# A change to a kernel

A Trainium2 kernel in raw Bass. Each change is traced through the code before it is run; then its result is given, and at the end why.

## The inputs

From the reference program:

~~~python
D_MODEL = 1024
BATCH = 1
SEQ = 1024
DEPTH = 2
GRID_W = 64
CTX_LEN = 256
D_MIX = 1024
HEAD_DIM = 64
EPS = 1e-6
A_GROUPS = 4
A_WIDTH = A_GROUPS * HEAD_DIM
CHUNK = 128
B_HEADS = 8
B_KV_HEADS = 2
B_GROUP = B_HEADS // B_KV_HEADS
B_WIDTH = B_HEADS * HEAD_DIM
B_KV_WIDTH = B_KV_HEADS * HEAD_DIM
Q_BLOCK = 128
ATTN_SCALE = HEAD_DIM ** -0.5
ROPE_THETA = 10000.0
HALF_ROT = HEAD_DIM // 2
ROPE_FREQS = HALF_ROT // 2
C_HEADS = 4
C_WIDTH = C_HEADS * HEAD_DIM
M_CHUNK = 128
F_BIAS_LO = 3.0
F_BIAS_HI = 6.0
SPLIT_SIZES = (A_WIDTH, A_WIDTH, A_WIDTH,
               B_WIDTH, B_KV_WIDTH, B_KV_WIDTH, B_WIDTH,
               C_WIDTH, C_WIDTH, C_WIDTH, C_WIDTH, C_WIDTH, 4 * C_HEADS)
D_IN = 3 * A_WIDTH + 2 * B_WIDTH + 2 * B_KV_WIDTH + 5 * C_WIDTH + 4 * C_HEADS
DEPTH_2 = 1
GLA_HEADS = 4
GLA_DK = 128
GLA_DV = 256
GLA_RANK = 16
GLA_TAU = 16.0
GLA_CHUNK = 64
GLA_QK = GLA_HEADS * GLA_DK
GLA_V = GLA_HEADS * GLA_DV
RET_HEADS = 4
RET_DK = 128
RET_DV = 256
def setup_inputs(seed=0):
    out = dict(first_inputs(seed))
    for name, value in second_inputs(seed + 1).items():
        if name != "x":
            out[name + "_2"] = value
    return out
def setup_inputs(seed=0):
    import zlib
    import numpy as np
    out = dict(_drawn_inputs(seed))
    spreads = {}
    factors = {'b_s': 8.0,
     'g_q': 8.0,
     'g_k': 8.0,
     'g_head': 5.52,
     'b_router_group_2': 3.547,
     'b_router_expert_2': 3.763}
    for name, (base, spread) in spreads.items():
        noise = np.random.default_rng([zlib.crc32(name.encode()), seed]).standard_normal(out[name].shape)
        drawn = base * np.exp(spread * noise) if base else spread * noise
        out[name] = __import__('jax').numpy.asarray(drawn.astype(out[name].dtype))
    for name, factor in factors.items():
        out[name] = (out[name] * factor).astype(out[name].dtype)
    return out
~~~

## The kernel

This version passes the check below. Parts that the changes do not touch are left out, as marked.

~~~python
from contextlib import ExitStack
import numpy as np
import concourse.bass as bass
from concourse import mybir
F32 = mybir.dt.float32
I32 = mybir.dt.int32
U32 = mybir.dt.uint32
ALU = mybir.AluOpType
ACT = mybir.ActivationFunctionType
AX = mybir.AxisListType.X
NC_T = 2
NL_T = 8
NT = NC_T + NL_T
# ... lines 14 to 24 left out
        self.sem, self.step, self.n, self.at, self.counted = sem, step, 0, {}, False
    def by(self, *key):
        self.n += self.step
        assert self.at.setdefault(key, self.n) == self.n, key
        return self.sem, self.step
    def of(self, *key):
        return self.sem, (self.at[key] if self.counted else self.at.get(key, 1))
# ... lines 32 to 38 left out
    def seq(self, e, ins):
        self.n += 1
        ins.then_inc(self.sem, 1)
        e.wait_ge(self.sem, self.n)
# ... lines 43 to 56 left out
def mm(e, out, pairs):
    n = len(pairs)
    for i, (l, r) in enumerate(pairs):
        ins = e.matmul(out, l, r, start=(i == 0), stop=(i == n - 1))
# ... lines 61 to 63 left out
        ins = e.transpose(o, i, idn)
# ... lines 65 to 71 left out
        self.arena, self.at = arena, 0
# ... lines 73 to 87 left out
    before = None
# ... lines 89 to 92 left out
        before = u
    next(before, None)
    next(before, None)
def program(nc, I, out):
    with ExitStack() as ctx:
# ... lines 98 to 106 left out
        def signal(name, step=1):
# ... lines 108 to 116 left out
        P = [psum[:, i, :] for i in range(8)]
        def a_log1p(e, dst, src):
            ao.seq(e, e.activation(dst, src, ACT.Abs))
            ao.seq(e, e.activation(dst, dst, ACT.Exp, scale=-1.0))
# ... lines 121 to 123 left out
        vo, ao, go = own("vector_step"), own("scalar_step"), own("gpsimd_step")
        met = {n: signal(n + "_met") for n in ("pe", "v", "a", "g")}
        def meet(e, who, stage):
            e.drain().then_inc(*met[who].by(stage))
            for n in met:
                if n != who:
                    e.wait_ge(*met[n].of(stage))
        def all_met(e, stage):
            for n in met:
                e.wait_ge(*met[n].of(stage))
        al = Arena(arena)
# ... lines 135 to 139 left out
        MODs, MOD2 = [al(24, 2), al(24, 2)], al(48, 2)
        cvec, ctmp = al(2, 8, 2), al(8, 2)
        fold = al(2)
# ... lines 143 to 152 stand in the diff
        wseq += [(n, g) for g in range(2) for n in ("bg", "bgm")]
        wseq += [(n, h) for h in range(4) for n in ("ret", "rg")]
        wseq += [(n, g) for g in range(2) for n in ("br", "brm")]
        wseq += [("out2", 0), ("out2", 1)]
        wseq += [("gu", n) for n in range(NB)]
        wat = {name: n % 3 for n, name in enumerate(wseq)}
# ... lines 159 to 161 left out
        def load_w(e, name, src, cols, freed=None):
            if freed is not None:
                e.wait_ge(*freed)
            e.dma_start(weight(name, cols), src).then_inc(*w_in_[wat[name]].by(name))
        def w_ready(name):
            return w_in_[wat[name]].of(name)
        proj, turned, prod = signal("pe_projected"), signal("pe_turned"), signal("pe_multiplied")
        acop, aexp, arst = signal("a_copied"), signal("a_exponentials"), signal("a_rstd")
        vsta, vcop, vmul = signal("v_statistics"), signal("v_copied"), signal("v_products")
        gmul = signal("g_products")
        const_in, stage_in = landed("constants_landed"), landed("stage_constants_landed")
        qk_in = landed("rotation_and_gains_landed")
        rows_in = [landed(f"rows_landed{t}") for t in range(NT)]
# ... lines 175 to 189 left out
        def sp_setup(e):
# ... lines 191 to 196 left out
            load_w(e, ("ada", 0, 0), I["w_ada"][0][0], 512)
            load_w(e, ("ada", 0, 1), I["w_ada"][0][1], 512)
            load_w(e, ("ada", 0, 2), I["w_ada"][0][2], 512)
# ... lines 200 to 219 left out
                e.activation(ctmp, cvec[:, i], ACT.Exp, scale=-1.0).then_inc(*aexp.by("silu", i))
        def a_inv_root(e, s_, n):
            ao.seq(e, e.activation(s_, s_, ACT.Ln, bias=eps, scale=1.0 / n))
# ... lines 223 to 228 stand in the diff
            e.tensor_copy(pad[:, :, 0:2], cvec[:, 0 if n < 2 else 1]).then_inc(*gmul.by("pad", n))
# ... lines 230 to 236 stand in the diff
                                   start=(s == 0), stop=(s == 1))
# ... lines 238 to 245 stand in the diff
            for j in range(4):
                ins = e.matmul(bank[:, 2 * j:2 * j + 2], mrow[:, j, :], fold, start=True, stop=True)
            ins.then_inc(*turned.by("ada", n, g))
        def v_ada_mod(e, n, g, bank):
            dst = (MODs[0], MODs[1], MOD2)[n]
            e.wait_ge(*turned.of("ada", n, g))
            e.tensor_tensor(dst[:, 4 * g:4 * g + 4, :], bank[:, 0:8].rearrange("p (j v) -> p j v", v=2),
                            bc(badd[n][:, 4 * g:4 * g + 4], 2), ALU.add).then_inc(*vmul.by("ada", n, g))
        al.at = top
# ... lines 255 to 260 stand in the diff
            if l == 0:
                return I["ctx"][tile(t), :] if t < NC_T else I["x"][tile(t - NC_T), :]
# ... lines 263 to 284 stand in the diff
            return (MODs[0], MODs[1], MOD2)[l]
        def a_norm_out(e, l, t, b):
            xT, v = xnT if l < 2 else xnT_2, 1 if t < NC_T else 0
            e.wait_ge(*vmul.of("am", l))
            e.wait_ge(*turned.of("norm", l, t, 0))
            for j in range(4):
                ins = e.activation(xT[:, j, tile(t)], b[:, tile(j)], ACT.Identity,
                                   bias=mod_of(l)[:, j, v:v + 1], scale=AM[:, j, v:v + 1])
            ins.then_inc(*acop.by("norm", l, t))
        def v_norm_out(e, l, t, b):
            xT, v = xnT if l < 2 else xnT_2, 1 if t < NC_T else 0
            e.wait_ge(*vmul.of("am", l))
            e.wait_ge(*turned.of("norm", l, t, 1))
            for j in range(4, 8):
# ... lines 299 to 336 stand in the diff
        t1a, t2a, t3a, t4a, sta = al(2, 512), al(2, 512), al(2, 256), al(2, 256), al(2, 16)
        def tiles_of(l):
            return list(range(0 if l < DEPTH - 1 else NC_T, NT))
# ... lines 340 to 352 stand in the diff
        def pe_gm_tile(e, l, t):
            w0, w1 = weight(("in", l, 0), 512), weight(("in", l, 1), 512)
            full = t in tiles_of(l)
            c0 = 0 if full else 256
# ... lines 357 to 367 stand in the diff
                   ).then_inc(*proj.by("gm0", l, t))
        def pe_gm(e, l):
            if l == 0:
                pe_gm_tile(e, l, 0)
            for p in range(NT // 2 + 1):
# ... lines 373 to 381 left out
                if p:
                    if p == 1:
                        e.wait_ge(*stage_in.of("gm", l))
                    for t in gm_pair(l, p - 1):
# ... lines 386 to 388 left out
                            e.wait_ge(*vmul.of("gmb", l, t - 2))
                        for g in range(4):
                            ins = e.matmul(P[4 + t % 2][:, g * 64:(g + 1) * 64], wsT[:, g, :],
# ... lines 392 to 398 stand in the diff
                if p:
                    ts = gm_pair(l, p - 1)
                    for t in ts:
# ... lines 402 to 410 left out
                    for t in ts:
                        v_ = sta[:, t % 2, 4:8]
                        e.wait_ge(*vsta.of("gm", l, t))
                        a_inv_root(e, v_, 64).then_inc(*arst.by("gm", l, t))
# ... lines 415 to 417 left out
                if p < NT // 2:
                    for t in (2 * p, 2 * p + 1):
                        e.wait_ge(*proj.of("gm1", l, t))
                        e.activation(KV[:, t, :], P[t % 2][:, 256:512], ACT.Copy).then_inc(*acop.by("kv", l, t))
                        if t in tiles_of(l):
                            if t - 4 in tiles_of(l):
                                e.wait_ge(*vmul.of("gmy", l, t - 4))
# ... lines 425 to 430 stand in the diff
            x_ = vu[:, t % 4, :]
            v4 = x_[:, 0:256].rearrange("p (g d) -> p g d", g=4)
            t1, t2, t3, t4, st = t1a[:, t % 2, :], t2a[:, t % 2, :], t3a[:, t % 2, :], t4a[:, t % 2, :], sta[:, t % 2, :]
# ... lines 434 to 462 left out
            e.wait_ge(*m)
            e.tensor_reduce(st[:, 4:8], q4, AX, ALU.add).then_inc(*vsta.by("gm", l, t))
            yield
            e.wait_ge(*arst.of("gm", l, t))
            e.tensor_tensor(v4, v4, bc(st[:, 4:8], 64), ALU.mult).then_inc(*vmul.by("gmn", l, t))
            yield
            e.wait_ge(*aexp.of("gmz", l, t))
            v_logsig(e, t4, zb[:, t % 4, :], t4).then_inc(*vsta.by("gmzlog", l, t))
            yield
            e.wait_ge(*aexp.of("gmzs", l, t))
            m = vo.did(e.tensor_tensor(t4, t4, zb[:, t % 4, :], ALU.mult))
            yield
            e.wait_ge(*m)
            m = vo.did(e.tensor_tensor(t4, t4, x_[:, 256:512], ALU.mult))
            yield
            e.wait_ge(*prod.of("gm", l, t))
            e.wait_ge(*stage_in.of("gm", l))
            e.tensor_tensor(q4, P[4 + t % 2][:, 0:256].rearrange("p (g d) -> p g d", g=4), bc(bsT, 64), ALU.add
                            ).then_inc(*vmul.by("gmb", l, t))
            yield
            e.wait_ge(*m)
# ... lines 484 to 490 stand in the diff
        mark = al.at
        rope, gqk = al(NL_T, 128), al(2, 64)
        qs, t1b, t2b, kds, stb = al(4, 512), al(2, 512), al(2, 512), al(4, 2, 128), al(2, 16)
        t1g, t2g = al(2, 512), al(2, 512)
        def sp_qk(e, l):
            load_w(e, ("in", l, 3), I["w_in"][3][l], 512, proj.of("gm0", l, NT - 1))
            load_w(e, ("in", l, 5), I["w_in"][5][l], 512, proj.of("gm1", l, NT - 1))
# ... lines 498 to 535 left out
        def a_qk(e, l):
            def norm(t, kind):
                n, x_, y_, z_, st = qk_parts(t, kind)
                e.wait_ge(*vsta.of("qk", l, t, kind))
                a_inv_root(e, st, 64).then_inc(*arst.by("qk", l, t, kind))
            for p in range(NT // 2 + 1):
# ... lines 542 to 559 left out
                if p < NT // 2:
                    if p == 0:
                        for t in ts:
                            norm(t, "k")
                    for t in gm_pair(l, p):
                        norm(t, "q")
                    units = a_gate(e, l, p)
                    next(units, None)
                    if p + 1 < NT // 2:
                        for t in (2 * p + 2, 2 * p + 3):
                            norm(t, "k")
# ... lines 571 to 596 left out
        def v_qk(e, l):
            e.wait_ge(*qk_in.of("qk", l))
            def part(t, kind):
# ... lines 600 to 605 left out
                e.wait_ge(*arst.of("qk", l, t, kind))
# ... lines 607 to 659 left out
        def v_gate(e, l, p):
            for t in gm_pair(l, p):
# ... lines 662 to 665 left out
                e.tensor_tensor(Y[:, t, 256:768], P[6], t1, ALU.mult).then_inc(*vmul.by("gate", l, t, 0))
# ... lines 667 to 670 left out
                e.tensor_tensor(Y[:, t, 768:1024], P[7][:, 256:512], t2[:, 0:256], ALU.mult
                                ).then_inc(*vmul.by("gate", l, t, 1))
                yield
        al.at = mark
        Pm, PT, sts = al(2, 2 * T), al(2 * T), al(4, 8)
        Of, pad1 = al(2, 128), al(8, 32)
        mrow1 = KV[:, 0:4, 0:128]
        S5 = psum[:, 0:5, :].rearrange("p b n -> p (b n)")
        def att_units(l):
            return [(t, h) for t in tiles_of(l) for h in range(0, 8, 2)]
# ... lines 681 to 699 stand in the diff
            if att_tiles(l, u) == NT:
                return S5[:, r * T:(r + 1) * T]
            return P[3 * r][:, 0:NC_T * 128]
# ... lines 703 to 706 left out
        def pe_att(e, l):
            units = att_units(l)
            bank_free = [None, None]
            def take(i):
                if bank_free[i]:
                    e.wait_ge(*bank_free[i])
            def turn_P(u, g):
# ... lines 714 to 717 left out
                bank_free[g % 2] = copied_P(l, u, g)
            def turn_values(u):
# ... lines 720 to 722 left out
                bank_free[1] = vmul.of("att", l, u)
            for u in range(len(units) + 2):
# ... lines 725 to 736 left out
                if 0 < u <= len(units):
                    v = u - 1
                    t, h = units[v]
                    ng = att_tiles(l, v) // 2
                    e.wait_ge(*aexp.of("att", l, v, 1))
                    for g in range(min(2, ng)):
                        turn_P(v, g)
                    for g in range(ng):
                        e.wait_ge(*copied_P(l, v, g))
                        if g + 2 < ng:
                            turn_P(v, g + 2)
                        if g == max(0, ng - 2) and v:
# ... lines 749 to 751 left out
                        for j in range(2):
                            for r in range(2):
                                ins = e.matmul(P[7][64 * r:64 * r + 64, 0:128],
                                               KV[:, 2 * g + j, 128 + 64 * (h // 4):192 + 64 * (h // 4)],
                                               PT[:, tile(4 * g + 2 * j + r)], start=(g == 0 and j == 0),
                                               stop=(g == ng - 1 and j == 1))
                    ins.then_inc(*prod.by("values", l, v))
                if u == len(units) + 1:
                    turn_values(u - 2)
# ... lines 761 to 772 stand in the diff
                if u < len(units):
                    st = sts[:, u % 4, :]
                    e.wait_ge(*prod.of("scores", l, u, 0, 1024 if att_tiles(l, u) == NT else 256))
# ... lines 776 to 791 left out
                if u > 1:
# ... lines 793 to 797 left out
                    for r in range(2):
                        yv = Y[:, t, 256 + 64 * (h + r):320 + 64 * (h + r)]
                        ins = e.scalar_tensor_tensor(yv, P[6][:, 64 * r:64 * r + 64], st[:, 6 + r:7 + r], yv, ALU.mult, ALU.mult)
# ... lines 801 to 809 stand in the diff
                if u:
                    for g in range(min(3, att_tiles(l, u - 1) // 2)):
                        e.wait_ge(*turned.of("P", l, u - 1, g))
                        e.activation(PT[:, half(g)], P[5 + g % 2], ACT.Copy).then_inc(*acop.by("PT", l, u - 1, g))
                if u < len(units):
                    n, st = att_tiles(l, u) * 128, sts[:, u % 4, :]
                    if u > 1:
                        e.wait_ge(*turned.of("P", l, u - 2, att_tiles(l, u - 2) // 2 - 1))
                    for r in range(2):
                        e.wait_ge(*vsta.of("att", l, u, r))
                        e.activation(Pm[:, u % 2, r * n:(r + 1) * n], att_scores(l, u, r), ACT.Exp, bias=st[:, 2 + r:3 + r],
                                     scale=0.125, accum_out=st[:, 4 + r:5 + r]).then_inc(*aexp.by("att", l, u, r))
# ... lines 822 to 827 left out
        al.at = keep
# ... lines 829 to 834 left out
        al.at = top
# ... lines 836 to 839 left out
        def sp_ml(e, l):
# ... lines 841 to 844 left out
            load_w(e, ("out", l, 1), I["w_out"][l][1], 512, proj.of("ml4", l, NT - 1))
# ... lines 846 to 885 left out
        def a_ml(e, l):
# ... lines 887 to 902 left out
            for t in range(NT):
                e.wait_ge(*proj.of("ml4", l, t))
                e.activation(kc[:, t, :], P[t % 2][:, 0:256], ACT.Copy, scale=0.125).then_inc(*acop.by("mlk", l, t))
                if t == 0:
                    e.wait_ge(*vsta.of("lf", l))
                    ao.seq(e, e.activation(B, LF, ACT.Abs))
                    ao.seq(e, e.activation(B, B, ACT.Exp, scale=-1.0))
# ... lines 910 to 967 left out
        def sp_gates(e, l):
            all_met(e, ("ml", l))
# ... lines 970 to 1165 left out
        def a_step(e, l, d, n):
# ... lines 1167 to 1176 left out
            if full and second(d, n) is not None:
                s_ = scst[:, d, 4:8]
                e.wait_ge(*vsta.of("hn", l, d, n))
                a_inv_root(e, s_, 64).then_inc(*arst.by("hn", l, d, n))
        def g_step(e, l, d, n):
# ... lines 1182 to 1195 left out
            if full and second(d, n) is not None:
                H3 = HF[:, c, :].rearrange("p (h n) -> p h n", h=4)
                e.wait_ge(*arst.of("hn", l, d, n))
# ... lines 1199 to 1201 left out
                e.tensor_tensor(Y[:, c, 768:1024], HF[:, c, :], Y[:, c, 768:1024], ALU.mult).then_inc(*gmul.by("y", l, d, n))
# ... lines 1203 to 1210 left out
        al.at = top
        yT = al(8, T)
        al.at = keep
# ... lines 1214 to 1227 left out
        def sp_out(e, l):
            all_met(e, ("scan", l))
            ts = tiles_of(l)
            if l == DEPTH - 1:
                load_w(e, ("lr",), I["w_lr"], 32, proj.of("ml6", 1, NT - 1))
                for t in range(NC_T):
                    e.dma_start(Y[:, t, :], I["ctx2"][tile(t), :]).then_inc(*rows_in[t].by("ctx2"))
            else:
                load_w(e, ("in", l + 1, 0), I["w_in"][0][l + 1], 512, proj.of("ml6", l, NT - 1))
            for n, t in enumerate(ts):
# ... lines 1238 to 1242 left out
                e.dma_start(xr[:, i, :], rows(l, t)).then_inc(*rows_in[2 + i].by("res", l, t))
# ... lines 1244 to 1249 left out
            else:
                load_w(e, ("in", l + 1, 1), I["w_in"][1][l + 1], 512, proj.of("out", l, NT - 1, 0))
# ... lines 1252 to 1295 left out
        def pe_out(e, l):
            w = [weight(("out", l, g), 512) for g in range(2)]
            ts, us = tiles_of(l), normed(l)
            def y_turn(n):
                for h in range(2):
# ... lines 1301 to 1304 left out
                    turn(e, [(y_bank(n, h)[:, tile(j)], Y[:, ts[n], tile(4 * h + j)]) for j in range(4)], ident
# ... lines 1306 to 1322 left out
            for n in range(len(ts) + (3 if l == DEPTH - 1 else 1)):
# ... lines 1324 to 1337 left out
                for u in us[n] if n <= len(ts) else []:
                    e.wait_ge(*vmul.of("norm", l + 1, u))
# ... lines 1340 to 1344 left out
                    else:
                        e.wait_ge(*acop.of("norm", l + 1, before))
                        e.wait_ge(*vcop.of("norm", l + 1, before))
                    pe_norm_turn(e, l + 1, u, P[6], P[7])
# ... lines 1349 to 1352 left out
        def a_out(e, l):
# ... lines 1354 to 1359 left out
            def stats(key, t, src, s_):
                if summed:
                    e.wait_ge(*arst.of(*summed[-1]))
                summed.append((key + "s", l, t))
                e.activation(sqo, src, ACT.Square, accum_out=s_).then_inc(*arst.by(key + "s", l, t))
            def root(key, t, s_):
                e.wait_ge(*arst.of(key + "s", l, t))
                a_inv_root(e, s_, 1024).then_inc(*arst.by(key, l, t))
# ... lines 1368 to 1370 left out
            if l == DEPTH - 1:
                for u in range(NC_T):
                    e.wait_ge(*rows_in[u].of("ctx2"))
                    stats("nin", u, Y[:, u, :], sso[:, 1, u:u + 1])
                    root("nin", u, sso[:, 1, u:u + 1])
            for n in range(len(ts) + (3 if l == DEPTH - 1 else 1)):
# ... lines 1377 to 1391 left out
                for u in us[n] if n <= len(ts) else []:
                    a_norm_out(e, l + 1, u, P[6])
# ... lines 1394 to 1401 left out
        def v_out(e, l):
# ... lines 1403 to 1410 left out
            v_am(e, l + 1)
            if l == 0:
                v_gate_diag(e, l, 1)
            else:
                for u in range(NC_T):
                    s_ = sso[:, 1, u:u + 1]
                    e.wait_ge(*arst.of("nin", l, u))
                    e.tensor_scalar(Y[:, u, :], Y[:, u, :], s_, None, ALU.mult).then_inc(*vmul.by("norm", l + 1, u))
            e.wait_ge(*acop.of("gate_row", l, 0, 1))
            for n in range(len(ts) + 1):
                if n < len(ts):
# ... lines 1422 to 1427 left out
                    for g in range(2):
# ... lines 1429 to 1431 left out
                        e.wait_ge(*rows_in[2 + i].of("res", l, t))
# ... lines 1433 to 1437 left out
                for u in us[n]:
                    v_norm_out(e, l + 1, u, P[7])
                if n < len(ts):
                    if l == DEPTH - 1:
                        e.wait_ge(*arst.of("out", l, t))
# ... lines 1443 to 1446 left out
                    e.wait_ge(*arst.of("nin", l, t))
                    e.tensor_scalar(Y[:, t, :], xo[:, i, :], sB, None, ALU.mult).then_inc(*vmul.by("norm", l + 1, t))
        al.at = top
# ... lines 1450 to 1458 left out
        al.at = work
# ... lines 1460 to 1485 left out
        def due(g, slots, after=0):
            return [(h, i) for h in range(4) for i, s in enumerate(slots) if SLOTS * h + s + after == g]
        def due_next(g, slots, after=0):
# ... lines 1489 to 1493 left out
        def sp_gla_weights(e, h):
            load_w(e, ("gla", h), I["w_gla"][h], 512,
                   proj.of("out", 1, NT - 1, h) if h < 2 else proj.of("gla", h - 2, NT - 1))
        def sp_gg_weights(e, h):
            load_w(e, ("gg", h), I["w_gg"][h], 256, proj.of("gg", h - 1, NL_T - 1) if h else proj.of("lr", NT - 1))
# ... lines 1499 to 1502 left out
        def sp_gla_const(e):
            sp_gla_weights(e, 1)
            sp_gg_weights(e, 0)
            all_met(e, ("layer", 1))
# ... lines 1507 to 1529 left out
        def pe_lr(e, t):
# ... lines 1531 to 1537 left out
            e.wait_ge(*acop.of("norm", 2, t))
            e.wait_ge(*vcop.of("norm", 2, t))
# ... lines 1540 to 1569 left out
        def a_gla_soft(e, h, i):
            d, n = divmod(i, 3)
            if n == 0:
# ... lines 1573 to 1577 left out
                ao.seq(e, e.activation(E, (BF, BB)[d][h % 2], ACT.Abs))
            elif n == 1:
                ao.seq(e, e.activation(E, E, ACT.Exp, scale=-1.0))
# ... lines 1581 to 1859 left out
        def a_gla_square(e, h, c):
# ... lines 1861 to 1866 left out
            e.activation(tm[:, c % 2, :], P[3][:, 0:256], ACT.Square, accum_out=s1).then_inc(*arst.by("gla_ss", h, c))
        def a_gla_root(e, h, c):
            s1 = gst[:, c % 2:c % 2 + 1]
            e.wait_ge(*arst.of("gla_ss", h, c))
            a_inv_root(e, s1, 256).then_inc(*arst.by("gla_o", h, c))
        def v_gla_out(e, h, c):
            e.wait_ge(*arst.of("gla_o", h, c))
# ... lines 1874 to 1990 left out
        al.at = ret_work
        sg2 = al(2, 512)
        def sp_merge(e, name):
            freed = {"bg": (proj.of("gla", 2, NT - 1), proj.of("gla", 3, NT - 1), proj.of("gg", 3, NL_T - 1),
# ... lines 1995 to 1997 left out
            for g in range(2):
                if name == "bg" and g:
                    all_met(e, ("gla",))
                load_w(e, (name, g), I["w_" + name][g], 512, freed[2 * g])
                load_w(e, (name + "m", g), I["w_" + name + "_m"][g], 512, freed[2 * g + 1])
# ... lines 2003 to 2056 left out
        al.at = ret_work
# ... lines 2058 to 2064 left out
        def sp_ret(e, h):
            load_w(e, ("ret", h), I["w_ret"][h], 512,
                   (proj.of("merge_m", "bg", 0, 7), proj.of("merge_m", "bg", 1, 7), proj.of("rg", 0, NT - 1),
                    proj.of("rg", 1, NT - 1))[h])
            load_w(e, ("rg", h), I["w_rg"][h], 256,
                   proj.of("merge_b", "bg", 1, 7) if h == 0 else proj.of("ret", h - 1, NT - 1))
            if h == 0:
                all_met(e, ("merged", "bg"))
# ... lines 2073 to 2264 left out
        def v_ret_out(e, h):
            e.wait_ge(*stage_in.of("ret", h))
            v_ret_scores(e, h, NC_T)
            for c in range(NC_T, NT):
# ... lines 2269 to 2282 left out
                e.wait_ge(*arst.of("ret_o", h, c))
# ... lines 2284 to 2289 left out
        def a_ret_out(e, h):
            for c in range(NC_T, NT):
# ... lines 2292 to 2301 left out
                e.activation(o_, P[2 + i][:, 0:256], ACT.Copy, accum_out=s1).then_inc(*acop.by("ret_o", h, c))
# ... lines 2303 to 2305 left out
                if c > NC_T:
                    e.wait_ge(*arst.of("ret_ss", h, c - 1))
                e.activation(ty, o_, ACT.Square, accum_out=s2).then_inc(*arst.by("ret_ss", h, c))
                e.wait_ge(*arst.of("ret_ss", h, c))
                a_inv_root(e, s2, 256).then_inc(*arst.by("ret_o", h, c))
# ... lines 2311 to 2338 left out
        al.at = ret_work
# ... lines 2340 to 2343 left out
        def sp_out2(e):
            load_w(e, ("out2", 0), I["w_out2"][0], 512, proj.of("merge_m", "br", 0, 7))
            load_w(e, ("out2", 1), I["w_out2"][1], 512, proj.of("merge_b", "br", 1, 7))
            all_met(e, ("merged", "br"))
            for t in range(NL_T):
                if t >= 2:
                    e.wait_ge(*vmul.of("out2x", t - 2, 1))
                e.dma_start(xr2[:, t % 2, :], X2[tile(t), :]).then_inc(*rows_in[t % 2].by("res2", t))
# ... lines 2352 to 2385 left out
        def a_out2(e):
# ... lines 2387 to 2392 left out
            for t in range(NL_T + 1):
# ... lines 2394 to 2400 left out
                if t < NL_T:
                    s_ = ss2[:, t:t + 1]
                    e.wait_ge(*vmul.of("out2x", t, 1))
                    if t:
                        e.wait_ge(*arst.of("out2s", t - 1))
                    e.activation(sq2, XO[:, t, :], ACT.Square, accum_out=s_).then_inc(*arst.by("out2s", t))
                    e.wait_ge(*arst.of("out2s", t))
                    a_inv_root(e, s_, 1024).then_inc(*arst.by("out2", t))
        def v_out2(e):
# ... lines 2410 to 2416 left out
            for t in range(NL_T + 1):
                if t < NL_T:
                    for g in range(2):
# ... lines 2420 to 2422 left out
                        e.wait_ge(*rows_in[t % 2].of("res2", t))
# ... lines 2424 to 2433 left out
                if t < NL_T:
                    s_ = ss2[:, t:t + 1]
                    e.wait_ge(*arst.of("out2", t))
                    e.tensor_scalar(Yc[:, t, :], XO[:, t, :], s_, None, ALU.mult).then_inc(*vmul.by("hn", t))
        al.at = ret_work
# ... lines 2439 to 2443 left out
        al.at = ret_work + 4104
# ... lines 2445 to 2447 left out
        al.at = ret_work
# ... lines 2449 to 2625 left out
        def sp_experts(e):
            freed = [proj.of("merge_m", "br", 1, 7), proj.of("out2", 7, 0), proj.of("out2", 7, 1)]
            e.wait_ge(*proj.of("logits"))
            for n in range(NB):
                load_w(e, ("gu", n), I["w_gu"][tile(n), :].rearrange("p (k n) -> p k n", k=8), 512,
                       freed[n] if n < 3 else proj.of("up", n - 3))
# ... lines 2632 to 2780 left out
        def sp_final(e):
            all_met(e, ("experts",))
# ... lines 2783 to 2793 left out
        def a_final(e):
            for i in range(NL_T + 2):
# ... lines 2796 to 2798 left out
                if 1 <= i <= NL_T:
                    t = i - 1
                    e.wait_ge(*vmul.of("final_x", t))
                    ao.seq(e, e.activation(sq3, Yc[:, t, :], ACT.Square, accum_out=ss3[:, t:t + 1]))
                    r = ss3[:, t:t + 1]
                    a_inv_root(e, r, 1024).then_inc(*arst.by("final", t))
        def v_final(e):
            for i in range(NL_T + 2):
# ... lines 2807 to 2812 left out
                if i >= 2:
                    t = i - 2
                    e.wait_ge(*arst.of("final", t))
                    if t == 0:
                        e.wait_ge(*stage_in.of("nfr"))
                    e.scalar_tensor_tensor(Yc[:, t, :], Yc[:, t, :], ss3[:, t:t + 1], nfr, ALU.mult, ALU.mult
                                           ).then_inc(*vmul.by("final", t))
# ... lines 2820 to 2828 stand in the diff
                meet(e, "pe", ("qk", l))
                pe_att(e, l)
                meet(e, "pe", ("att", l))
# ... lines 2832 to 2837 left out
                meet(e, "pe", ("layer", l))
# ... lines 2839 to 2849 left out
            pe_experts(e)
            meet(e, "pe", ("experts",))
        def vector(e):
# ... lines 2853 to 2862 stand in the diff
                meet(e, "v", ("qk", l))
                v_att(e, l)
                meet(e, "v", ("att", l))
# ... lines 2866 to 2871 left out
                meet(e, "v", ("layer", l))
# ... lines 2873 to 2885 left out
            meet(e, "v", ("experts",))
            v_final(e)
        def scalar(e):
# ... lines 2889 to 2897 stand in the diff
                meet(e, "a", ("qk", l))
                a_att(e, l)
                meet(e, "a", ("att", l))
# ... lines 2901 to 2906 left out
                meet(e, "a", ("layer", l))
# ... lines 2908 to 2920 left out
            a_final(e)
        def gpsimd(e):
            g_pad(e, 0, pad0)
# ... lines 2924 to 2930 stand in the diff
                g_pad(e, l + 1, pad1)
                meet(e, "g", ("att", l))
                e.memset(gcol, 0.0).then_inc(*gmul.by("gcol", l))
# ... lines 2934 to 2937 left out
                meet(e, "g", ("layer", l))
# ... lines 2939 to 3017 left out
def _constants():
# ... lines 3019 to 3039 left out
    for n, p in enumerate((row, col)):
# ... lines 3041 to 3049 left out
    for n, p in enumerate((row, col)):
# ... lines 3051 to 3068 left out
    for n, L in enumerate(LEVELS):
# ... lines 3070 to 3080 left out
def _inputs(x):
# ... lines 3082 to 3086 left out
    lists = {n: [] for n in ("w_ada", "b_ada", "g_norm", "w_s", "b_s", "g_q", "g_k", "b_gates", "g_head", "w_out")}
    w_in = [[] for _ in W1]
# ... lines 3089 to 3094 left out
    for l in range(2):
        lists["w_ada"].append(_groups(x["w_ada"][l], sp[:6]))
# ... lines 3097 to 3104 left out
        lists["w_out"].append(_groups(x["w_out"][l], sp[:2]))
        for g, a in enumerate(_groups(x["w_in"][l], cols)):
            w_in[g].append(a)
    r.update(lists)
    r["w_in"] = w_in
    return second_inputs(r, x)
def _flat(r):
    out = {}
    for k, v in r.items():
        if isinstance(v, list):
            out.update(_flat({f"{k}_{i}": a for i, a in enumerate(v)}))
# ... lines 3116 to 3118 left out
def _named(r, nc, prefix=""):
    out = {}
    for k, v in (r.items() if isinstance(r, dict) else enumerate(r)):
# ... lines 3122 to 3137 left out
~~~

## The check

Each version is built for the chip and then run in the instruction-level simulator with its race detector on. The run must end, and the outputs must be finite and agree with the reference within bounds. A version can fail by a data race, a semaphore race, a deadlock, NaN or inf, wrong values, a read of memory that it has not written, or a refusal by the build. The simulator fills memory that was never written with NaN and refuses most reads of bytes that still belong to an earlier tile. The race detector takes semaphore waits and drains, with what follows from them, as order. Queue order serves between TensorE's matmuls and transposes, except in the row-tile case below; on another engine it does not order a compute instruction's write after an earlier compute instruction's read, whatever the distance. It also counts as data races, when nothing orders them, two engines on one PSUM bank and 32-partition quadrant, reads included; two matmuls from different row tiles of one tiling mode into one bank and quadrant; and two Pool instructions in which different Q7 cores both read or both write the same 16 partitions, the cores being counted from each operand's start partition. A wait on an engine's compute instruction covers its earlier compute instructions. Most reads of SBUF or PSUM bytes last written under another tensor's name are refused, padding included.

## Change 1, to the kernel above

~~~diff
--- before.py
+++ after.py
@@ -143,10 +143,12 @@
         badd = [al(24), al(24), al(48)]
         gns, nf = al(3, 8), al(8)
         top = al.at
-        wseq = [("ada", 0, g) for g in range(6)]
+        def ada_later(l):
+            return [(0, 4), (0, 5)] + [(1, g) for g in range(6)] if l == 0 else [(2, g) for g in range(12)]
+        wseq = [("ada", 0, g) for g in range(4)]
         for l in range(DEPTH):
-            wseq += [("in", l, g) for g in (0, 1, 2, 3, 5)]
-            wseq += [("ada", l + 1, g) for g in range(6 * (l + 1))]
+            wseq += [("in", l, g) for g in ((1, 0, 2, 3, 5) if l == 0 else (0, 1, 2, 3, 5))]
+            wseq += [("ada",) + a for a in ada_later(l)]
             wseq += [("in", l, 4), ("in", l, 6), ("out", l, 0), ("out", l, 1)]
         wseq += [("lr",)]
         wseq += [("gla", 0), ("gla", 1), ("gg", 0), ("gla", 2), ("gla", 3), ("gg", 2)]
@@ -223,6 +225,10 @@
             return e.activation(s_, s_, ACT.Exp, scale=-0.5)
         def ada_src(n, g):
             return I["w_ada"][n][g] if n < 2 else I["w_ada2"][g]
+        def ada_before(n, g):
+            if (n, g) == (1, 0):
+                return (0, 5)
+            return (n, g - 1) if g and (n, g) != (0, 4) else None
         def g_pad(e, n, pad):
             go.seq(e, e.memset(pad, 0.0))
             e.wait_ge(*vmul.of("silu", 0 if n < 2 else 1))
@@ -230,7 +236,7 @@
         def pe_ada(e, n, g, pad, bank):
             w = weight(("ada", n, g), 512)
             e.wait_ge(*w_ready(("ada", n, g)))
-            e.wait_ge(*gmul.of("pad", n))
+            e.wait_ge(*gmul.of("pad", 1 if (n, g) in ((0, 4), (0, 5)) else n))
             for s in range(2):
                 for j in range(4):
                     ins = e.matmul(bank[32 * j:32 * j + 32, :], pad[:, 2 * j + s, :], w[:, 2 * j + s, :],
@@ -238,8 +244,8 @@
             ins.then_inc(*proj.by("ada", n, g))
         def v_ada_row(e, n, g, mrow, bank):
             e.wait_ge(*proj.of("ada", n, g))
-            if g:
-                e.wait_ge(*turned.of("ada", n, g - 1))
+            if ada_before(n, g):
+                e.wait_ge(*turned.of("ada", *ada_before(n, g)))
             e.tensor_copy(mrow, bank.rearrange("p (j c) -> p j c", j=4)).then_inc(*vcop.by("ada", n, g))
         def pe_ada_turn(e, n, g, mrow, bank):
             e.wait_ge(*vcop.of("ada", n, g))
@@ -255,6 +261,7 @@
         xnT, Y = al(8, T), al(NT, 1024)
         AM, gates_b = al(8, 2), al(16)
         keep = al.at
+        al.at += 11520
         mrow0, pad0 = al(4, 128), al(8, 32)
         n_ss, n_sq = al(NT), al(1024)
         def rows(l, t):
@@ -263,22 +270,31 @@
             return X1[tile(t), :]
         def sp_rows_in(e):
             for t in range(NT):
+                if t == 3:
+                    load_w(e, ("ada", 0, 3), I["w_ada"][0][3], 512, proj.of("ada", 0, 0))
+                    load_w(e, ("in", 0, 1), I["w_in"][1][0], 512, proj.of("ada", 0, 1))
+                if t == 5:
+                    load_w(e, ("in", 0, 0), I["w_in"][0][0], 512, proj.of("ada", 0, 2))
                 e.dma_start(Y[:, t, :], rows(0, t)).then_inc(*rows_in[t].by("in", 0))
-            for g in range(3, 6):
-                load_w(e, ("ada", 0, g), I["w_ada"][0][g], 512, proj.of("ada", 0, g - 3))
         def pe_ada0(e):
             e.wait_ge(*const_ready())
             e.wait_ge(*vmul.of("ones"))
-            for g in range(6):
-                pe_ada(e, 0, g, pad0, P[(2 * g) % 8])
-                pe_ada_turn(e, 0, g, mrow0, P[(2 * g + 1) % 8])
+            for g in range(4):
+                pe_ada(e, 0, g, pad0, P[0])
+                pe_ada_turn(e, 0, g, mrow0, P[1])
+                if g == 2:
+                    for t in range(3):
+                        pe_norm(e, t)
         def v_ada0(e):
-            for g in range(6):
-                v_ada_row(e, 0, g, mrow0, P[(2 * g) % 8])
-                v_ada_mod(e, 0, g, P[(2 * g + 1) % 8])
+            for g in range(4):
+                v_ada_row(e, 0, g, mrow0, P[0])
+                v_ada_mod(e, 0, g, P[1])
+                if g == 2:
+                    for t in range(3):
+                        v_norm_scale(e, t)
         def v_am(e, l):
             M = mod_of(l)
-            e.wait_ge(*vmul.of("ada", l, 5 if l < 2 else 11))
+            e.wait_ge(*vmul.of("ada", l, (3, 5, 11)[l]))
             vo.seq(e, e.tensor_scalar(AM, M[:, 8:16, :], 1.0, None, ALU.add))
             e.tensor_tensor(AM, AM, bc(gns[:, l, :], 2), ALU.mult).then_inc(*vmul.by("am", l))
         def mod_of(l):
@@ -299,38 +315,31 @@
                 ins = e.tensor_scalar(xT[:, j, tile(t)], b[:, tile(j - 4)], AM[:, j, v:v + 1], mod_of(l)[:, j, v:v + 1],
                                       ALU.mult, ALU.add)
             ins.then_inc(*vcop.by("norm", l, t))
-        def a_norm(e):
-            for t in range(NT):
-                e.wait_ge(*rows_in[t].of("in", 0))
-                ins = e.activation(n_sq, Y[:, t, :], ACT.Square, accum_out=n_ss[:, t:t + 1])
-                ao.seq(e, ins)
-            a_inv_root(e, n_ss, 1024).then_inc(*arst.by("norm", 0))
-            for t in range(NT):
-                a_norm_out(e, 0, t, P[2 * (t % 4)])
-        def v_norm(e):
-            e.wait_ge(*arst.of("norm", 0))
-            for t in range(NT + 1):
-                if t < NT and t % 2:
-                    e.tensor_scalar(Y[:, t, :], Y[:, t, :], n_ss[:, t:t + 1], None, ALU.mult
-                                    ).then_inc(*vmul.by("norm", 0, t))
-                if t:
-                    v_norm_out(e, 0, t - 1, P[2 * ((t - 1) % 4) + 1])
+        def norm_banks(t):
+            return [(P[6], P[7]), (P[4], P[5]), (P[2], P[3])][t] if t < 3 else (P[6], P[7])
+        def a_norm_stats(e, t):
+            e.wait_ge(*rows_in[t].of("in", 0))
+            ao.seq(e, e.activation(n_sq, Y[:, t, :], ACT.Square, accum_out=n_ss[:, t:t + 1]))
+            a_inv_root(e, n_ss[:, t:t + 1], 1024).then_inc(*arst.by("norm", 0, t))
+        def v_norm_scale(e, t):
+            e.wait_ge(*arst.of("norm", 0, t))
+            e.tensor_scalar(Y[:, t, :], Y[:, t, :], n_ss[:, t:t + 1], None, ALU.mult).then_inc(*vmul.by("norm", 0, t))
         def g_norm(e):
-            e.wait_ge(*arst.of("norm", 0))
-            for t in range(0, NT, 2):
+            for t in range(3, NT):
+                e.wait_ge(*arst.of("norm", 0, t))
                 e.tensor_scalar(Y[:, t, :], Y[:, t, :], n_ss[:, t:t + 1], None, ALU.mult
                                 ).then_inc(*gmul.by("norm", 0, t))
         def pe_norm_turn(e, l, t, b0, b1):
             for h in range(2):
                 turn(e, [((b1 if h else b0)[:, tile(j)], Y[:, t, tile(4 * h + j)]) for j in range(4)], ident
                      ).then_inc(*turned.by("norm", l, t, h))
-        def pe_norm(e):
-            for t in range(NT):
-                e.wait_ge(*(vmul if t % 2 else gmul).of("norm", 0, t))
-                if t >= 4:
-                    e.wait_ge(*acop.of("norm", 0, t - 4))
-                    e.wait_ge(*vcop.of("norm", 0, t - 4))
-                pe_norm_turn(e, 0, t, P[2 * (t % 4)], P[2 * (t % 4) + 1])
+        def pe_norm(e, t):
+            e.wait_ge(*(vmul if t < 3 else gmul).of("norm", 0, t))
+            if t >= 3:
+                u = 0 if t == 3 else t - 1
+                e.wait_ge(*acop.of("norm", 0, u))
+                e.wait_ge(*vcop.of("norm", 0, u))
+            pe_norm_turn(e, 0, t, *norm_banks(t))
         al.at = keep
         KV, wsT, bsT = al(NT, 256), al(4, 128), al(4)
         vu, zb = al(4, 512), al(4, 256)
@@ -340,13 +349,11 @@
         def gm_pair(l, p):
             return [t for t in (2 * p, 2 * p + 1) if t in tiles_of(l)]
         def sp_gm(e, l):
-            if l == 0:
-                load_w(e, ("in", 0, 0), I["w_in"][0][0], 512, proj.of("ada", 0, 3))
-                load_w(e, ("in", 0, 1), I["w_in"][1][0], 512, proj.of("ada", 0, 4))
-            all_met(e, ("norm", 0) if l == 0 else ("layer", l - 1))
+            if l:
+                all_met(e, ("layer", l - 1))
             e.dma_start(wsT, I["w_s"][l]).then_inc(*stage_in.by("w_s", l))
             e.dma_start(bsT, I["b_s"][l]).then_inc(*stage_in.by("gm", l))
-            load_w(e, ("in", l, 2), I["w_in"][2][l], 512, proj.of("ada", 0, 5) if l == 0 else proj.of("out", 0, NT - 1, 1))
+            load_w(e, ("in", l, 2), I["w_in"][2][l], 512, proj.of("ada", 0, 3) if l == 0 else proj.of("out", 0, NT - 1, 1))
             e.dma_start(rope, I["k_rope1"]).then_inc(*qk_in.by("rope", l))
             e.dma_start(gqk[:, 0, :], I["g_q"][l].partition_broadcast(128)).then_inc(*qk_in.by("g_q", l))
             e.dma_start(gqk[:, 1, :], I["g_k"][l].partition_broadcast(128)).then_inc(*qk_in.by("qk", l))
@@ -357,11 +364,19 @@
             if t == 0:
                 e.wait_ge(*w_ready(("in", l, 0)))
                 e.wait_ge(*w_ready(("in", l, 1)))
+            if l == 0:
+                e.wait_ge(*acop.of("norm", 0, t))
+                e.wait_ge(*vcop.of("norm", 0, t))
             if t > 1:
                 e.wait_ge(*(acop.of("gmz", l, t - 2) if t - 2 in tiles_of(l) else acop.of("kv", l, t - 2)))
             mm(e, P[t % 2][:, c0:512], [(xnT[:, k, tile(t)], w1[:, k, c0:512]) for k in range(8)]
                ).then_inc(*proj.by("gm1", l, t))
+            if l == 0 and 3 <= t + 2 < NT:
+                pe_norm(e, t + 2)
             if full:
+                if l == 0 and t == 0:
+                    e.wait_ge(*acop.of("norm", 0, 2))
+                    e.wait_ge(*vcop.of("norm", 0, 2))
                 if t - 2 in tiles_of(l):
                     e.wait_ge(*acop.of("gmx", l, t - 2))
                 mm(e, P[2 + t % 2], [(xnT[:, k, tile(t)], w0[:, k, :]) for k in range(8)]
@@ -392,7 +407,14 @@
                                            x_[:, g * 64:(g + 1) * 64], start=True, stop=True)
                         ins.then_inc(*prod.by("gm", l, t))
         def a_gm(e, l):
-            if l:
+            if l == 0:
+                for t in range(3):
+                    a_norm_stats(e, t)
+                for t in range(3):
+                    a_norm_out(e, 0, t, norm_banks(t)[0])
+                for t in range(3, 5):
+                    a_norm_stats(e, t)
+            else:
                 for t in (NT - 2, NT - 1):
                     e.wait_ge(*stored[t % 2].of(l - 1, t))
             for p in range(NT // 2 + 1):
@@ -425,6 +447,10 @@
                                 e.wait_ge(*prod.of("gm", l, t - 4))
                             e.activation(zb[:, t % 4, :], P[t % 2][:, 0:256], ACT.Copy
                                          ).then_inc(*acop.by("gmz", l, t))
+                            if l == 0 and 3 <= t + 2 < NT:
+                                a_norm_out(e, 0, t + 2, norm_banks(t + 2)[0])
+                                if t + 4 < NT:
+                                    a_norm_stats(e, t + 4)
                             e.wait_ge(*proj.of("gm0", l, t))
                             e.activation(vu[:, t % 4, :], P[2 + t % 2], ACT.Copy).then_inc(*acop.by("gmx", l, t))
         def v_gm_tile(e, l, t):
@@ -484,7 +510,14 @@
             e.wait_ge(*vmul.of("gmb", l, t))
             e.tensor_tensor(Y[:, t, 0:256], t3, t4, ALU.mult).then_inc(*vmul.by("gmy", l, t))
         def v_gm(e, l):
+            if l == 0:
+                v_am(e, 0)
+                for t in range(3):
+                    v_norm_out(e, 0, t, norm_banks(t)[1])
             for p in range(NT // 2):
+                for t in (2 * p + 2, 2 * p + 3):
+                    if l == 0 and 3 <= t < NT:
+                        v_norm_out(e, 0, t, norm_banks(t)[1])
                 lockstep([v_gm_tile(e, l, t) for t in gm_pair(l, p)])
         al.at = keep
         KV, kT, qT = al(NT, 256), al(2, T), al(4, T)
@@ -681,19 +714,18 @@
         def att_tiles(l, u):
             return NC_T if att_units(l)[u][0] < NC_T else NT
         def ada_steps(l, u):
-            ng, step = (6, 6) if l == 0 else (12, 2)
+            ng, step = (8, 4) if l == 0 else (12, 2)
             mul = (u - 2) // step if u >= 2 and (u - 2) % step == 0 and (u - 2) // step < ng else None
             tr = (u - 3) // step if u >= 3 and (u - 3) % step == 0 and (u - 3) // step < ng else None
             return mul, tr
         def sp_att(e, l):
             freed = [proj.of("q", l, NT - 1), proj.of("gate", l, NT - 1, 0), proj.of("gate", l, NT - 1, 1)]
-            ng = 6 if l == 0 else 12
-            for g in range(ng):
-                load_w(e, ("ada", l + 1, g), ada_src(l + 1, g), 512,
-                       freed[g] if g < 3 else proj.of("ada", l + 1, g - 3))
-            load_w(e, ("in", l, 4), I["w_in"][4][l], 512, proj.of("ada", l + 1, ng - 3))
-            load_w(e, ("in", l, 6), I["w_in"][6][l], 272, proj.of("ada", l + 1, ng - 2))
-            load_w(e, ("out", l, 0), I["w_out"][l][0], 512, proj.of("ada", l + 1, ng - 1))
+            later = ada_later(l)
+            for i, a in enumerate(later):
+                load_w(e, ("ada",) + a, ada_src(*a), 512, freed[i] if i < 3 else proj.of("ada", *later[i - 3]))
+            load_w(e, ("in", l, 4), I["w_in"][4][l], 512, proj.of("ada", *later[-3]))
+            load_w(e, ("in", l, 6), I["w_in"][6][l], 272, proj.of("ada", *later[-2]))
+            load_w(e, ("out", l, 0), I["w_out"][l][0], 512, proj.of("ada", *later[-1]))
         def copied_P(l, u, g):
             return (acop if g < 3 else vcop).of("PT", l, u, g)
         def att_scores(l, u, r):
@@ -761,12 +793,12 @@
                 mul, tr = ada_steps(l, u)
                 if mul is not None:
                     take(0)
-                    pe_ada(e, l + 1, mul, pad1, P[5])
-                    bank_free[0] = vcop.of("ada", l + 1, mul)
+                    pe_ada(e, *ada_later(l)[mul], pad1, P[5])
+                    bank_free[0] = vcop.of("ada", *ada_later(l)[mul])
                 if tr is not None:
                     take(1)
-                    pe_ada_turn(e, l + 1, tr, mrow1, P[6])
-                    bank_free[1] = vmul.of("ada", l + 1, tr)
+                    pe_ada_turn(e, *ada_later(l)[tr], mrow1, P[6])
+                    bank_free[1] = vmul.of("ada", *ada_later(l)[tr])
         def v_att(e, l):
             units = att_units(l)
             for u in range(len(units) + 2):
@@ -801,9 +833,9 @@
                     ins.then_inc(*vmul.by("att", l, u - 2))
                 mul, tr = ada_steps(l, u)
                 if mul is not None:
-                    v_ada_row(e, l + 1, mul, mrow1, P[5])
+                    v_ada_row(e, *ada_later(l)[mul], mrow1, P[5])
                 if tr is not None:
-                    v_ada_mod(e, l + 1, tr, P[6])
+                    v_ada_mod(e, *ada_later(l)[tr], P[6])
         def a_att(e, l):
             units = att_units(l)
             for u in range(len(units) + 1):
@@ -2820,9 +2852,6 @@
         def tensor(e):
             pe_ada0(e)
             for l in range(DEPTH):
-                if l == 0:
-                    pe_norm(e)
-                    meet(e, "pe", ("norm", 0))
                 pe_gm(e, l)
                 meet(e, "pe", ("gm", l))
                 pe_qk(e, l)
@@ -2853,10 +2882,6 @@
             v_setup(e)
             v_ada0(e)
             for l in range(DEPTH):
-                if l == 0:
-                    v_am(e, 0)
-                    v_norm(e)
-                    meet(e, "v", ("norm", 0))
                 v_gm(e, l)
                 meet(e, "v", ("gm", l))
                 v_qk(e, l)
@@ -2889,9 +2914,6 @@
             e.preload_act_table_set("natural_log_exp_and_others")
             a_setup(e)
             for l in range(DEPTH):
-                if l == 0:
-                    a_norm(e)
-                    meet(e, "a", ("norm", 0))
                 a_gm(e, l)
                 meet(e, "a", ("gm", l))
                 a_qk(e, l)
@@ -2924,7 +2946,6 @@
             for l in range(DEPTH):
                 if l == 0:
                     g_norm(e)
-                    meet(e, "g", ("norm", 0))
                 meet(e, "g", ("gm", l))
                 g_qk(e, l)
                 meet(e, "g", ("qk", l))
~~~

### Trace

1. Hunks in order.
- `wseq`: ada(0,4) and ada(0,5) move to layer 0's attention; layer 0 loads `in` as 1,0,2,3,5. Touches the slots n % 3.
- `ada_before`, `pe_ada`, `v_ada_row`: wait keys for `turned` and `pad`.
- `al.at += 11520`: moves mrow0, pad0, n_ss, n_sq.
- `sp_rows_in`, `pe_ada0`, `v_ada0`: four groups in P[0]/P[1], with norm of tiles 0..2 interleaved. `v_am` waits on group 3.
- The norm becomes per tile: banks (6,7), (4,5), (2,3), then always (6,7). GpSimd scales tiles 3..9.
- `sp_gm`, `pe_gm_tile`, `a_gm`, `v_gm`: the remaining norm work moves into the gm stage, with no "norm" meeting.
- `ada_steps`, `sp_att`, `pe_att`, `v_att`: eight groups at step 4.
- The ("norm", 0) meetings go.

2. Weight slots. ada(0,0..3) take 0,1,2,0; in1 takes 1, in0 2, in2 0, in3 1, in5 2; the eight later groups take 0,1,2,0,1,2,0,1; in4, in6, out0 and out1 take 2,0,1,2. Before and after there are 21 names up to out1 (6+5+6+4 and 4+5+8+4), so later slots do not move. ada(0,3) waits on proj ada(0,0), in1 on ada(0,1), in0 on ada(0,2), in2 on ada(0,3): each is the previous owner.
Does in3 overwrite in1 too early? It waits on `proj.of("gm0", l, NT - 1)`, which follows gm1 of that tile on PE, so it is covered. in5 now takes in0's slot and waits only on gm1, but SP already waited on gm0 for in3. `later[-3]`, `later[-2]`, `later[-1]` are positions 14, 15, 16, the owners before 17, 18, 19. Closed.

3. Space. The gm buffers from `keep` are 2560+512+4+2048+1024+1024+1024+512+512+32 = 9252 floats. rope and gqk, loaded during gm, occupy 10240..11392 (KV 2560, kT 2560, qT 5120 before them, with T = 1280). The norm buffers start at 11520 and end at 13302, below the end of qk's own buffers (18592), which already fit. No overlap during gm; qs overlaps them only after the gm meeting.

4. Start-up. SP issues rows 0..2, then waits for proj ada(0,0) and (0,1); neither needs a later row. Rows 3 and 4 follow, then proj ada(0,2), then in0 and rows 5..9. PE after group 2 waits vmul norm 0..2, which need arst 0..2 and so rows 0..2. ada(0,3) has been requested by then. No cycle here.
P[0] is rewritten for g+1 after `vcop.of("ada", n, g)` was waited on in the turn. P[1] is rewritten after vcop of g, which follows the vector's `v_ada_mod` of g-1. Both closed.

5. Scalar statistics. `ao.seq` waits after each Square, so n_sq is not rewritten early. Tiles 0..4 come up front, 5..9 at t = 1..5 through `a_norm_stats(e, t + 4)`. Every column of n_ss is written before its scaler reads it. `v_am(0)` needs `M[:, 8:16]`, groups 2 and 3, which vmul ada(0,3) covers.

6. PE in gm at layer 0, first trips. Tile 0: gm1 into P[0], then gm0 into P[2] after acop and vcop of norm 2, which frees banks 2 and 3. Tile 1: gm1 into P[1], then `pe_norm(e, 3)`, which waits on GpSimd's norm 3 and on norm 0 having left banks 6/7. Vector emits `v_norm_out` for 0..2 before its loop, and for 3 at p = 0 ahead of `lockstep`. Scalar emits `a_norm_out` 3 after gmz of tile 1. These proceed.
Tile 2: gm1, then `pe_norm(e, 4)`, which waits on acop and vcop norm 3. Both are reachable.

7. Middle trip. Tile 3: gm1, then `pe_norm(e, 5)`, where `u = 0 if t == 3 else t - 1` gives u = 4, hence `e.wait_ge(*vcop.of("norm", 0, u))` on norm 4. Who increments that? Vector, `v_norm_out(e, 0, 4, ...)`, emitted by `for t in (2 * p + 2, 2 * p + 3)` at p = 1. That stands after `lockstep` of pair 0 in program order.
What does that lockstep need? Each `v_gm_tile` contains `e.wait_ge(*prod.of("gm", l, t))` before gmb and gmy. So vcop norm 4 requires prod gm 0 and 1.

8. Where does PE issue prod gm 0 and 1? In `pe_gm`, in the `if p:` block at p = 1, for `gm_pair(l, p - 1)`. That block ends with `ins.then_inc(*prod.by("gm", l, t))`, and `def a_gm` follows directly, so nothing in the body comes after it. All tile calls of a trip therefore stand in the left-out lines 373 to 381, ahead of the products.
Which tiles belong to p = 1 is not printed. Since `if p:` already excludes p = 0 from the products, trip p = 0 must do something in those lines, and tile 0 alone is called before the loop. Tile 1 at p = 0 and tiles 2, 3 at p = 1, as scalar's `for t in (2 * p, 2 * p + 1)` pairs them, or tiles 2p+1 and 2p+2, both put tile 3 ahead of the products of pair 0. Only a loop one pair later, with p = 0 empty, would put tile 3 after them.

9. With tile 3 ahead, the cycle is: PE stands in `pe_norm(e, 5)` on vcop norm 4; vector stands in pair 0 on prod gm 0; PE would issue prod gm 0 only after tile 3. Scalar then stands in `a_norm_out(e, 0, 5, ...)` on turned norm 5 and breaks nothing. Each wait is on a queue's own later instruction, so timing cannot rescue it. In the old code the norm finished before gm, so vector owed PE nothing between tiles.

10. Attention. `(8, 4)` multiplies at u = 2, 6, ..., 30 and turns at u = 3, ..., 31, inside 42 trips (40 units). `ada_before` gives None for (0,4), (0,4) for (0,5), (0,5) for (1,0). pad1 is written by `g_pad(e, 1, pad1)` from the same `cvec[:, 0]` that pad0 takes, and (0,4), (0,5) wait on pad 1. P[5] and P[6] go through `take`. Closed.

11. Weighing. Slots, space, start-up and attention close. The one fault met is the wait cycle between PE's norm of tile 5, vector's pair 0 and PE's products for pair 0. It rests on the placement of tile 3 in the left-out lines, which the printed structure makes very likely. The forecast is a deadlock during the gm stage of layer 0.

Verdict before the run: it deadlocks (chance of passing: 23 in 100).

### Result

The version deadlocked.

~~~text
DeadlockException: Deadlock detected!
simulate(): machine quiescent with 55 timeline(s) still parked — deadlock:
  core 0 I-17194: parked on SemWait { wait: SyncWait { sync_type: semaphore, id: 112, ant_name: Some("pe_multiplied"), wait_mode: sem_ge_imm, wait_value: Some(1), wait_reg: None }, receive_overhead_ns: 11 }
  core 0 I-237: parked on SemWait { wait: SyncWait { sync_type: semaphore, id: 117, ant_name: Some("v_copied"), wait_mode: sem_ge_imm, wait_value: Some(9), wait_reg: None }, receive_overhead_ns: 29 }
  core 0 I-25365: parked on SemWait { wait: SyncWait { sync_type: semaphore, id: 111, ant_name: Some("pe_turned"), wait_mode: sem_ge_imm, wait_value: Some(15), wait_reg: None }, receive_overhead_ns: 8 }
~~~

## Trying a fix

Step 9 found this cycle. `v_copied` 9 is norm 4 (four ada copies, then norms 0 to 4), where PE stands; `pe_multiplied` 1 is vector's wait for product 0; `pe_turned` 15 is scalar's wait for norm 5. Vector must evacuate later norms before the product wait.

~~~diff
--- before.py
+++ after.py
@@ -502,4 +502,8 @@
             m = vo.did(e.tensor_tensor(t4, t4, x_[:, 256:512], ALU.mult))
             yield
+            if l == 0 and t % 2 == 0:
+                for u in (t + 4, t + 5):
+                    if u < NT:
+                        v_norm_out(e, 0, u, norm_banks(u)[1])
             e.wait_ge(*prod.of("gm", l, t))
             e.wait_ge(*stage_in.of("gm", l))
@@ -513,10 +517,7 @@
             if l == 0:
                 v_am(e, 0)
-                for t in range(3):
+                for t in range(4):
                     v_norm_out(e, 0, t, norm_banks(t)[1])
             for p in range(NT // 2):
-                for t in (2 * p + 2, 2 * p + 3):
-                    if l == 0 and 3 <= t < NT:
-                        v_norm_out(e, 0, t, norm_banks(t)[1])
                 lockstep([v_gm_tile(e, l, t) for t in gm_pair(l, p)])
         al.at = keep
~~~

Norms 4 and 5 now leave P[7] before vector waits for product 0, and every later pair does likewise. Putting norm 5 before the whole pair would block scalar, which needs that pair's statistics first; the middle placement supplies them. Either likely pairing of PE tiles is served. The risk lies in the left-out order of `lockstep` and scalar's `gmzs` lines, or in a race that the deadlock hid. Chance of passing: 77 in 100.

The patched version passed the check.

The pass confirms that moving the norms ahead of the product wait cures the cycle. Neither hunk ran alone. Vector now evacuates two norms before it takes up the products of each of pairs 0 to 2; the change otherwise stands. "Vector must" is too strong: an order change on PE's side was untested. "every later pair does likewise" is false: `u < NT` gives pairs 3 and 4 none. "Either likely pairing" guessed at left-out lines. The patched version was not run on a chip.

## Why change 1 failed

Rule, from the code and the message: a wait cycle between in-order queues never resolves. The earlier kernel finished all norms and met at ("norm", 0) before gm, so no norm wait of PE fell between the vector's gm pairs. A chip would hang too: the Trainium skill's hang page lists an unsatisfiable set of semaphore waits as a cause.

The trace in hindsight. Steps 7 to 9 decided it. Step 3 is false in "end at 13302": 11520 + 512 + 256 + 10 + 1024 = 13322, before any rounding by the arena code left out; that is still far below 18592, so the closure stands. Step 9 overstates in "vector owed PE nothing between tiles": PE's product block already waited on `vmul.of("gmb", l, t - 2)`; what the old code lacked was a wait of PE on vector's norm inside gm. It also says "Each wait is on a queue's own later instruction", but each is on another queue's later instruction. Step 8 rested on the left-out lines that call `pe_gm_tile`; the deadlock settles that tile 3 precedes the products of pair 0. Whether tile 4 does too stays open, since the patched version passes norm 5 ahead of the product wait in either case.

To carry over. When work that one engine owes another is moved into a pipelined loop, place the program orders of the engines involved side by side and check that each owed instruction stands ahead of any wait on work that the other engine issues only after its wait for the owed instruction, whether directly or through a third engine.
